# A change to a kernel

A Trainium2 kernel in Tile for eight cores. Each change is traced through the code before it is run; then its result is given, and at the end why.

## The inputs

From the reference program:

~~~python
D_MODEL = 1024
BATCH = 1
SEQ = 256
DEPTH = 2
N_A_LAYERS = DEPTH // 2
N_B_LAYERS = DEPTH - N_A_LAYERS
A_CHUNK = 128
A_GROUPS = 8
A_WIDTH = 2 * D_MODEL
A_GROUP_DIM = A_WIDTH // A_GROUPS
B_HEADS = 16
B_HEAD_DIM = D_MODEL // B_HEADS
B_BLOCK = 256
B_TOPK = 3
B_QCHUNK = 32
N_EXPERTS = 64
TOP_K = 8
N_GROUPS = 8
TOPK_GROUPS = 4
EXPERT_DIM = 256
SHARED_DIM = 256
ROUTED_SCALE = 2.5
MOE_ROW_BLOCK = 128
RMS_EPS = 1e-6
LN_EPS = 1e-5
NEG_INF = -1e30
kernel_name = 'hybrid_gmlp_moba_moe_yoco'
_drawn_inputs = setup_float32
def setup_float32(seed: int = 0) -> dict:
    key = jax.random.key(0)
    ks = jax.random.split(key, 32)
    f32 = jnp.float32
    def nrm(k, shape, s):
        return jax.random.normal(k, shape, f32) * s
    D = D_MODEL
    return {
        'x': nrm(ks[0], (BATCH, SEQ, D), 1.0),
        'c': nrm(ks[1], (BATCH, D), 1.0),
        'ada_w': nrm(ks[2], (DEPTH, D, 6 * D), 0.2 * D ** -0.5),
        'ada_b': nrm(ks[3], (DEPTH, 6 * D), 0.02),
        'norm_mix': 1.0 + nrm(ks[4], (DEPTH, D), 0.02),
        'norm_ffn': 1.0 + nrm(ks[5], (DEPTH, D), 0.02),
        'a_w_in': nrm(ks[6], (N_A_LAYERS, D, 2 * A_WIDTH), D ** -0.5),
        'a_b_in': nrm(ks[7], (N_A_LAYERS, 2 * A_WIDTH), 0.02),
        'a_ln_g': 1.0 + nrm(ks[8], (N_A_LAYERS, A_WIDTH), 0.02),
        'a_ln_b': nrm(ks[9], (N_A_LAYERS, A_WIDTH), 0.02),
        'a_w_s': nrm(ks[10], (N_A_LAYERS, A_GROUPS, A_CHUNK, A_CHUNK), 0.5 * A_CHUNK ** -0.5),
        'a_b_s': 1.0 + nrm(ks[11], (N_A_LAYERS, A_GROUPS, A_CHUNK), 0.02),
        'a_w_out': nrm(ks[12], (N_A_LAYERS, A_WIDTH, D), A_WIDTH ** -0.5),
        'kv_norm': 1.0 + nrm(ks[13], (D,), 0.02),
        'kv_ada_w': nrm(ks[14], (D, 2 * D), 0.2 * D ** -0.5),
        'kv_ada_b': nrm(ks[15], (2 * D,), 0.02),
        'kv_w_k': nrm(ks[16], (D, D), D ** -0.5),
        'kv_w_v': nrm(ks[17], (D, D), D ** -0.5),
        'b_w_q': nrm(ks[18], (N_B_LAYERS, D, D), D ** -0.5),
        'b_w_o': nrm(ks[19], (N_B_LAYERS, D, D), D ** -0.5),
        'moe_router': nrm(ks[20], (DEPTH, D, N_EXPERTS), D ** -0.5),
        'moe_bias': nrm(ks[21], (DEPTH, N_EXPERTS), 0.01),
        'moe_w_gate': nrm(ks[22], (DEPTH, N_EXPERTS, D, EXPERT_DIM), D ** -0.5),
        'moe_w_up': nrm(ks[23], (DEPTH, N_EXPERTS, D, EXPERT_DIM), D ** -0.5),
        'moe_w_down': nrm(ks[24], (DEPTH, N_EXPERTS, EXPERT_DIM, D), EXPERT_DIM ** -0.5),
        'sh_w_gate': nrm(ks[25], (DEPTH, D, SHARED_DIM), D ** -0.5),
        'sh_w_up': nrm(ks[26], (DEPTH, D, SHARED_DIM), D ** -0.5),
        'sh_w_down': nrm(ks[27], (DEPTH, SHARED_DIM, D), SHARED_DIM ** -0.5),
        'final_norm': 1.0 + nrm(ks[28], (D,), 0.02),
    }
def setup_float32(seed=0):
    import zlib
    import numpy as np
    out = dict(_drawn_inputs(seed))
    spreads = {}
    factors = {'norm_mix': 8.0,
     'norm_ffn': 3.374,
     'a_b_in': 8.0,
     'a_ln_g': 8.0,
     'a_ln_b': 8.0,
     'a_b_s': 8.0,
     'kv_norm': 8.0,
     'kv_ada_w': 3.145,
     'kv_ada_b': 8.0,
     'final_norm': 2.739}
    for name, (base, spread) in spreads.items():
        noise = np.random.default_rng([zlib.crc32(name.encode()), seed]).standard_normal(out[name].shape)
        drawn = base * np.exp(spread * noise) if base else spread * noise
        out[name] = __import__('jax').numpy.asarray(drawn.astype(out[name].dtype))
    for name, factor in factors.items():
        out[name] = (out[name] * factor).astype(out[name].dtype)
    return out
def setup_inputs():
    return {k: jnp.asarray(v).astype(jnp.bfloat16) for k, v in setup_float32(0).items()}
~~~

## The kernel

This version passes the check below.

~~~python
from contextlib import ExitStack
from concourse import mybir, bass
BF = mybir.dt.bfloat16
F16 = mybir.dt.float16
F32 = mybir.dt.float32
AF = mybir.ActivationFunctionType
ALU = mybir.AluOpType
AX = mybir.AxisListType
W = ("core_a", "core_b", "hbm")
G = [list(range(8))]
NEXP = 9
def input_shard_spec():
    return {
        "c": (None, W),
        "ada_w": (None, W, None),
        "kv_ada_w": (W, None),
        "a_ln_g": (None, W),
        "a_ln_b": (None, W),
        "a_w_s": (None, W, None, None),
        "a_b_s": (None, W, None),
        "a_w_out": (None, W, None),
        "kv_w_k": (None, W),
        "kv_w_v": (None, W),
        "b_w_q": (None, None, W),
        "b_w_o": (None, W, None),
        "moe_w_gate": (None, W, None, None),
        "moe_w_up": (None, W, None, None),
        "moe_w_down": (None, W, None, None),
        "sh_w_gate": (None, None, W),
        "sh_w_up": (None, None, W),
        "sh_w_down": (None, W, None),
    }
def kernel(tc, ins, outs):
    nc = tc.nc
    es = ExitStack()
    with es:
        cst = es.enter_context(tc.tile_pool(name="cst", bufs=1))
        exp = es.enter_context(tc.tile_pool(name="exp", bufs=NEXP))
        wk = es.enter_context(tc.tile_pool(name="wk", bufs=2))
        ps = es.enter_context(tc.tile_pool(name="ps", bufs=4, space=bass.MemoryType.PSUM))
        pacc = es.enter_context(tc.tile_pool(name="pacc", bufs=1, space=bass.MemoryType.PSUM))
        tiles = {}
        def T(shape, dt, name):
            if name not in tiles:
                tiles[name] = cst.tile(shape, dt, name=name)
            return tiles[name]
        def bank(name):
            return ps.tile([128, 512], F32, name=name, tag="bk")
        def bankh(name, dt=F16):
            return ps.tile([128, 1024], dt, name=name, tag="bk")
        def accs(name):
            return [pacc.tile([128, 512], F32, name=f"{name}{i}", tag=f"acc{i}") for i in range(4)]
        adaA_d = T([128, 8, 16], F32, "adaA_d")
        adaB_d = T([128, 8, 32], F32, "adaB_d")
        adaC_d = T([128, 8, 64], F32, "adaC_d")
        bn_d = T([128, 8, 12], F32, "bn_d")
        wt_d = [T([8, 8, 32], F16, f"wt_d{l}") for l in range(2)]
        XB = T([128, 4, 2048], F16, "XB")
        XD = T([128, 1, 2048], F16, "XD")
        def xv_(t, i):
            return t[:, i, :].rearrange("p (a b) -> p a b", a=8)
        ag_d = [xv_(XB, 0), xv_(XB, 1), xv_(XB, 0)]
        rs_d = [xv_(XB, 2), xv_(XB, 3), xv_(XB, 2), xv_(XD, 0)]
        fin_d = XB[0:32].rearrange("p a b -> p (a b)").bitcast(BF).rearrange("p (r d) -> p r d", r=8)
        shared = [adaA_d, adaB_d, adaC_d, bn_d, *wt_d, XB, XD]
        cc = es.enter_context(tc.collective(replica_groups=G, shared_outs=[t[:] for t in shared], sems=14))
        es.enter_context(tc.manual_schedule())
        semi = iter(cc.sems)
        def xchg(dst, src, **kw):
            s = next(semi)
            inc = cc.remote_dma_broadcast_einops(dst, src, remote_sem=s, **kw)
            cc.wait_inc(s, inc, acquire=[dst])
        def send(dst, src, **kw):
            s = next(semi)
            inc = cc.remote_dma_broadcast_einops(dst, src, remote_sem=s, **kw)
            return lambda: cc.wait_inc(s, inc, acquire=[dst])
        def ag(dst, src):
            xchg(dst, src, repeat="R p f -> S p R f")
        def agk(dst, src):
            xchg(dst.rearrange("p k (r t) -> p k r t", r=8), src, repeat="R p k f -> S p k R f")
        def a2a(dst, src):
            xchg(dst, src, rearrange="R p S f -> S p R f")
        SYNC = mybir.DependencyInfo(mybir.DependencyClass.Sync, mybir.DependencyReason.DATA)
        gates = []
        def gate(inst):
            gates.append(inst)
        def bulk(out, in_):
            i = nc.sync.dma_start(out=out, in_=in_)
            for g in gates:
                tc.add_manual_dep(i.ins, g.ins.name, SYNC, reason="pace")
            gates.clear()
            return i
        def warm(n, w=None):
            if n:
                p = bank(f"p_warm{len(warm_n)}")
                warm_n.append(1)
                for j in range(n):
                    nc.tensor.matmul(out=p[:, 0:128], lhsT=onesb[:], rhs=onesb[:], start=True, stop=True)
        warm_n = []
        early = [exp.tile([128, 6144], BF, name=f"early{i}", tag="ex") for i in range(2)]
        adw = exp.tile([128, 6144], BF, name="adw0", tag="ex")
        adw_src = ins["ada_w"][0]
        crow = T([1, 128], BF, "crow")
        bulk(crow[:], ins["c"][:, :])
        xt = early[0][:, 0:2048].rearrange("p (t d) -> p t d", t=2)
        xsrc = ins["x"][0].rearrange("(t p) d -> p t d", p=128)
        bulk(xt[:, 0, :], xsrc[:, 0, :])
        bulk(xt[:, 1, :], xsrc[:, 1, :])
        bulk(adw[:, 0:2048], adw_src[:, 0:2048])
        vec1 = T([128, 128], BF, "vec1")
        nc.scalar.dma_start(out=vec1[0:96, :], in_=ins["ada_b"].rearrange("l (r c) -> (l r) c", c=128))
        nc.scalar.dma_start(out=vec1[96:112, :], in_=ins["norm_mix"].rearrange("l (r c) -> (l r) c", c=128))
        nc.scalar.dma_start(out=vec1[112:128, :], in_=ins["norm_ffn"].rearrange("l (r c) -> (l r) c", c=128))
        pid_sp = nc.sync.partition_id()
        w_in = ins["a_w_in"][0].rearrange("(k p) n -> p k n", p=128)
        winu = early[1][:, 0:2048].rearrange("p (k n) -> p k n", k=8)
        winv = early[1][:, 2048:4096].rearrange("p (k n) -> p k n", k=8)
        wout = early[1][:, 4096:6144].rearrange("p (k n) -> p k n", k=2)
        bvrow = T([1, 256], BF, "bvrow")
        bulk(winv, w_in[:, :, bass.ds(pid_sp * 256 + 2048, 256)])
        bulk(bvrow[:], ins["a_b_in"][:, bass.ds(pid_sp * 256 + 2048, 256)])
        vec2 = T([38, 128], BF, "vec2")
        wsr = T([128, 128], BF, "wsr")
        bsrow = T([1, 128], BF, "bsrow")
        Lb = T([128, 256], BF, "Lb")
        xo = T([32, 1024], BF, "ob")
        bulk(wsr[:], ins["a_w_s"][0, 0])
        bulk(bsrow[:], ins["a_b_s"][0])
        bulk(Lb[:], ins["a_ln_b"][0:1, :].broadcast_to([128, 256]))
        b_in = ins["a_b_in"][0].rearrange("(r c) -> r c", c=128)
        bulk(vec2[36:38, :], b_in[bass.ds(pid_sp * 2, 2), :])
        bulk(vec2[32:34, :], ins["a_ln_g"][0].rearrange("(r c) -> r c", c=128))
        bulk(vec2[34:36, :], ins["a_ln_b"][0].rearrange("(r c) -> r c", c=128))
        bulk(vec2[0:16, :], ins["kv_ada_b"].rearrange("(r c) -> r c", c=128))
        bulk(vec2[16:24, :], ins["kv_norm"].rearrange("(r c) -> r c", c=128))
        bulk(vec2[24:32, :], ins["final_norm"].rearrange("(r c) -> r c", c=128))
        rt, mbias, shg, shu, shd = [], [], [], [], []
        for l in range(2):
            rt.append(T([128, 8, 64], BF, f"rt{l}"))
            mbias.append(T([32, 64], BF, f"mb{l}"))
            shg.append(T([128, 8, 32], BF, f"shg{l}"))
            shu.append(T([128, 8, 32], BF, f"shu{l}"))
            shd.append(T([32, 1024], BF, f"shd{l}"))
        def load_moe_small(l):
            bulk(rt[l][:], ins["moe_router"][l].rearrange("(k p) n -> p k n", p=128))
            bulk(mbias[l][:], ins["moe_bias"][l : l + 1, :].broadcast_to([32, 64]))
            bulk(shg[l][:], ins["sh_w_gate"][l].rearrange("(k p) n -> p k n", p=128))
            bulk(shu[l][:], ins["sh_w_up"][l].rearrange("(k p) n -> p k n", p=128))
            bulk(shd[l][:], ins["sh_w_down"][l])
        later = {}
        wts = [[], []]
        def stream():
            for l in range(2):
                for e in range(8):
                    t = exp.tile([128, 6144], BF, name=f"ex{l}{e}", tag="ex")
                    g = t[:, 0:2048].rearrange("p (k f) -> p k f", k=8)
                    u = t[:, 2048:4096].rearrange("p (k f) -> p k f", k=8)
                    d = t[:, 4096:6144].rearrange("p (f n) -> p f n", f=2)
                    wts[l].append((g, u, d))
                    yield bulk(g, ins["moe_w_gate"][l, e].rearrange("(k p) f -> p k f", p=128))
                    yield bulk(u, ins["moe_w_up"][l, e].rearrange("(k p) f -> p k f", p=128))
                    yield bulk(d, ins["moe_w_down"][l, e].rearrange("(f p) n -> p f n", p=128))
                if l == 0:
                    adw1 = exp.tile([128, 6144], BF, name="adw1", tag="ex")
                    later["ada"] = adw1
                    yield bulk(adw1[:, 0:2048], ins["ada_w"][1][:, 0:2048])
                    yield bulk(adw1[:, 2048:4096], ins["ada_w"][1][:, 2048:4096])
                    yield bulk(adw1[:, 4096:6144], ins["ada_w"][1][:, 4096:6144])
                    at = exp.tile([128, 6144], BF, name="attw", tag="ex")
                    later["kv"] = at[:, 0:2048]
                    yield bulk(at[:, 0:2048], ins["kv_ada_w"][:, :])
                    for j, (nm, src) in enumerate((("q", ins["b_w_q"][0]), ("k", ins["kv_w_k"]), ("v", ins["kv_w_v"]))):
                        t = at[:, 2048 + j * 1024 : 3072 + j * 1024].rearrange("p (k n) -> p k n", k=8)
                        later[nm] = t
                        yield bulk(t, src.rearrange("(k p) n -> p k n", p=128))
                    later["o"] = at[:, 5120:6144]
                    load_moe_small(1)
                    yield bulk(at[:, 5120:6144], ins["b_w_o"][0])
        st = stream()
        def feed(n):
            for _ in range(n):
                next(st, None)
        ident = T([128, 128], F16, "ident")
        identb = T([128, 128], BF, "identb")
        onesb = T([128, 128], BF, "onesb")
        one_row = T([1, 128], BF, "one_row")
        epsc = T([128, 1], F32, "epsc")
        mhalf = T([128, 2], F32, "mhalf")
        cmask = T([128, 128], BF, "cmask")
        sel = T([8, 8, 128], F16, "sel")
        nc.scalar.preload_act_table(AF.Gelu_apprx_tanh)
        nc.gpsimd.memset(ident[:], 0.0)
        nc.gpsimd.affine_select(out=ident[:], in_=ident[:], compare_op=ALU.not_equal, fill=1.0, base=0, pattern=[[-1, 128]], channel_multiplier=1)
        nc.vector.memset(onesb[:], 1.0)
        nc.vector.memset(one_row[:], 1.0)
        nc.vector.memset(epsc[:], 1e-6)
        nc.vector.memset(mhalf[:], -0.5)
        nc.vector.tensor_copy(out=identb[:], in_=ident[:])
        p = bank("p_c")
        nc.tensor.matmul(out=p[:, 0:1], lhsT=crow[:], rhs=one_row[:, 0:1], start=True, stop=True)
        cth = T([128, 1], F32, "cth")
        ccol = T([128, 1], F32, "ccol")
        csil = T([128, 1], F16, "csil")
        nc.vector.tensor_copy(out=ccol[:], in_=p[:, 0:1])
        nc.scalar.activation(out=cth[:], in_=ccol[:], func=AF.Tanh, scale=0.5)
        nc.vector.tensor_scalar(out=cth[:], in0=cth[:], scalar1=0.5, scalar2=0.5, op0=ALU.mult, op1=ALU.add)
        nc.vector.tensor_mul(out=csil[:], in0=cth[:], in1=ccol[:])
        warm(38)
        po = T([128, 8, 8, 32], F16, "po")
        jv = po[:].rearrange("p a b c -> p (a b c)").bitcast(BF)
        ssx = T([128, 2], F32, "ssx")
        rsx = T([128, 2], F32, "rsx")
        nc.scalar.activation(out=jv[:, 0:1024], in_=xt[:, 0, :], func=AF.Square, accum_out=ssx[:, 0:1])
        nc.vector.scalar_tensor_tensor(out=jv[:, 1024:2048], in0=xt[:, 1, :], scalar=1.0, in1=xt[:, 1, :], op0=ALU.mult, op1=ALU.mult, accum_out=ssx[:, 1:2])
        nc.vector.tensor_scalar(out=rsx[:], in0=ssx[:], scalar1=1.0 / 1024, scalar2=1e-6, op0=ALU.mult, op1=ALU.add)
        nc.gpsimd.tensor_tensor(out=rsx[:], in0=rsx[:], in1=mhalf[:], op=ALU.pow)
        def ada_part(dst_sb, wtile, c0, n, o0=0):
            p = bank(f"p_ada{c0}_{o0}")
            for j in range(n):
                nc.tensor.matmul(out=p[:, j : j + 1], lhsT=wtile[:, (c0 + j) * 128 : (c0 + j + 1) * 128], rhs=csil[:], start=True, stop=True)
            return nc.vector.tensor_copy(out=dst_sb[:, o0 : o0 + n], in_=p[:, 0:n])
        adaA_s = T([128, 16], F32, "adaA_s")
        gate(ada_part(adaA_s, adw, 0, 16))
        ag(adaA_d[:], adaA_s[:])
        bulk(winu, w_in[:, :, bass.ds(pid_sp * 256, 256)])
        bulk(adw[:, 2048:4096], adw_src[:, 2048:4096])
        dg = T([128, 2, 128], F16, "dg")
        for t in range(2):
            nc.vector.tensor_scalar(out=dg[:, t, :], in0=ident[:], scalar1=rsx[:, t : t + 1], scalar2=None, op0=ALU.mult)
        pv1 = bankh("p_v1", BF)
        nc.tensor.transpose(out=pv1[:, 0:128], in_=vec1[:], identity=identb[:])
        vc = T([128, 166], F32, "vc")
        nc.vector.tensor_copy(out=vc[:, 0:128], in_=pv1[:, 0:128])
        V2 = 128
        px = accs("px")
        def pxv(k):
            return px[k // 2][:, (k % 2) * 256 : (k % 2) * 256 + 256]
        KO = [0, 4, 1, 5, 2, 6, 3, 7]
        for k in KO:
            for t in range(2):
                nc.tensor.matmul(out=pxv(k)[:, t * 128 : (t + 1) * 128], lhsT=xt[:, t, k * 128 : (k + 1) * 128], rhs=dg[:, t, :], start=True, stop=True)
        warm(14)
        mod = T([128, 112], F32, "mod")
        def ada_sum(dst, c0, n, parts):
            t = wk.tile([128, 64], F32, name=f"as{c0}", tag="adas")
            nc.vector.tensor_reduce(out=t[:, 0:n], in_=dst[:].rearrange("p r c -> p c r"), axis=AX.X, op=ALU.add)
            for a, b0, m in parts:
                nc.vector.tensor_add(out=mod[:, c0 + a : c0 + a + m], in0=t[:, a : a + m], in1=vc[:, b0 : b0 + m])
        ada_sum(adaA_d, 0, 16, [(0, 0, 16)])
        Amix = T([128, 8], F32, "Amix")
        nc.vector.scalar_tensor_tensor(out=Amix[:], in0=mod[:, 8:16], scalar=1.0, in1=vc[:, 96:104], op0=ALU.add, op1=ALU.mult)
        h0 = early[0][:, 2048:4096].bitcast(F16).rearrange("p (t d) -> p t d", t=8)
        for k in KO:
            if k < 4:
                nc.vector.tensor_scalar(out=h0[:, k, :], in0=pxv(k), scalar1=Amix[:, k : k + 1], scalar2=mod[:, k : k + 1], op0=ALU.mult, op1=ALU.add)
            else:
                nc.scalar.activation(out=h0[:, k, :], in_=pxv(k), func=AF.Identity, scale=Amix[:, k : k + 1], bias=mod[:, k : k + 1])
        wT = T([128, 128], BF, "wT")
        p = bankh("p_ws", BF)
        nc.tensor.transpose(out=p[:, 0:128], in_=wsr[:], identity=identb[:])
        nc.vector.tensor_copy(out=wT[:], in_=p[:, 0:128])
        nc.gpsimd.affine_select(out=wT[:], in_=wT[:], compare_op=ALU.is_ge, fill=0.0, base=0, pattern=[[1, 128]], channel_multiplier=-1)
        ea = wk.tile([128, 2, 8, 128], BF, name="ea", tag="oh", bufs=1)[:].rearrange("p a b c -> p (a b c)")
        eb = wk.tile([128, 8, 256], F16, name="eb", tag="ohT", bufs=1)[:].rearrange("p a b -> p (a b)")
        v = ea[:, 0:1024].bitcast(F32).rearrange("p (a b) -> p a b", a=2)
        bst = T([128, 2, 6], F32, "bst")
        pg = [bank(f"p_gv{t}") for t in range(2)]
        for i, k in enumerate(KO):
            for t in range(2):
                nc.tensor.matmul(out=pg[t][:, 0:256], lhsT=h0[:, k, t * 128 : (t + 1) * 128], rhs=winv[:, k, :], start=(i == 0), stop=False)
        for t in range(2):
            nc.tensor.matmul(out=pg[t][:, 0:256], lhsT=one_row[:], rhs=bvrow[:], start=False, stop=True)
        for t in range(2):
            nc.scalar.activation(out=v[:, t, :], in_=pg[t][:, 0:256], func=AF.Gelu_apprx_tanh)
            gb = nc.vector.bn_stats(out=bst[:, t, :], in_=v[:, t, :])
        ag(bn_d[:], bst[:].rearrange("p a b -> p (a b)"))
        gate(gb)
        bulk(adw[:, 4096:6144], adw_src[:, 4096:6144])
        bulk(wout, ins["a_w_out"][0].rearrange("(d p) n -> p d n", p=128))
        bulk(xo[:], ins["x"][0, bass.ds(pid_sp * 32, 32), :])
        load_moe_small(0)
        nc.tensor.transpose(out=pv1[:, 128:166], in_=vec2[:], identity=identb[0:38, 0:38])
        nc.vector.tensor_copy(out=vc[:, 128:166], in_=pv1[:, 128:166])
        u = ea[:, 1024:1536].bitcast(F16).rearrange("p (a b) -> p a b", a=2)
        for d in range(2):
            p = bank(f"p_gu{d}")
            for k in range(8):
                nc.tensor.matmul(out=p[:, 0:256], lhsT=winu[:, k, d * 128 : (d + 1) * 128], rhs=h0[:, k, :], start=(k == 0), stop=(k == 7))
            nc.scalar.activation(out=u[:, d, :], in_=p[:, 0:256], func=AF.Gelu_apprx_tanh, bias=vc[:, V2 + 36 + d : V2 + 37 + d])
        Cb = eb[:, 0:512].bitcast(F32).rearrange("p (a b) -> p a b", a=2)
        p = bank("p_cb")
        for d in range(2):
            nc.tensor.matmul(out=p[:, d * 128 : (d + 1) * 128], lhsT=Lb[:, d * 128 : (d + 1) * 128], rhs=wT[:], start=True, stop=False)
            nc.tensor.matmul(out=p[:, d * 128 : (d + 1) * 128], lhsT=one_row[:], rhs=bsrow[:], start=False, stop=True)
        nc.scalar.copy(out=Cb.rearrange("p a b -> p (a b)"), in_=p[:, 0:256])
        nc.scalar.preload_act_table_set("natural_log_exp_and_others")
        vn = ea[:, 1536:2048].bitcast(F16).rearrange("p (a b) -> p a b", a=2)
        mv = T([128, 2, 2], F32, "mv")
        rs2 = T([128, 2], F32, "rs2")
        for t in range(2):
            nc.vector.bn_aggr(out=mv[:, t, :], in_=bn_d[:, :, t * 6 : (t + 1) * 6])
        nc.vector.tensor_scalar(out=rs2[:], in0=mv[:, :, 1], scalar1=1e-5, scalar2=None, op0=ALU.add)
        nc.gpsimd.tensor_tensor(out=rs2[:], in0=rs2[:], in1=mhalf[:], op=ALU.pow)
        for t in range(2):
            nc.vector.tensor_scalar(out=vn[:, t, :], in0=v[:, t, :], scalar1=mv[:, t, 0:1], scalar2=rs2[:, t : t + 1], op0=ALU.subtract, op1=ALU.mult)
        psv = [bank(f"p_sv{d}") for d in range(2)]
        warm(10)
        for t in range(2):
            for d in range(2):
                nc.tensor.matmul(out=psv[d][:, t * 128 : (t + 1) * 128], lhsT=vn[:, t, d * 128 : (d + 1) * 128], rhs=wT[:], start=True, stop=True)
        y = eb[:, 512:1024].rearrange("p (a b) -> p a b", a=2)
        for d in range(2):
            tmp = wk.tile([128, 2, 128], F32, name=f"svt{d}", tag="svt")
            nc.vector.scalar_tensor_tensor(
                out=tmp[:], in0=psv[d][:, 0:256].rearrange("p (a b) -> p a b", a=2), scalar=vc[:, V2 + 32 + d : V2 + 33 + d],
                in1=Cb[:, d : d + 1, :].broadcast_to([128, 2, 128]), op0=ALU.mult, op1=ALU.add)
            nc.vector.tensor_mul(out=y[:, d, :], in0=tmp[:].rearrange("p a b -> p (a b)"), in1=u[:, d, :])
        adaB_s = T([128, 32], F32, "adaB_s")
        gB = ada_part(adaB_s, adw, 16, 32)
        ag(adaB_d[:], adaB_s[:])
        gate(gB)
        feed(1)
        def evac_gate(acc, gcol, dst, between=None):
            sm = next(semi)
            inc = 0
            for half in range(2):
                last = {}
                for j in (0, 2, 1, 3):
                    D = half * 4 + j
                    o = po[:, :, D, :]
                    i = acc[D // 2][:, (D % 2) * 256 : (D % 2) * 256 + 256].rearrange("p (s t) -> p s t", s=8)
                    if j < 2:
                        last[0] = nc.vector.tensor_scalar(out=o, in0=i, scalar1=mod[:, gcol + D : gcol + D + 1], scalar2=None, op0=ALU.mult)
                    else:
                        last[1] = nc.scalar.activation(out=o, in_=i, func=AF.Copy, scale=mod[:, gcol + D : gcol + D + 1])
                inc += cc.remote_dma_broadcast_einops(
                    dst[:, :, half * 128 : half * 128 + 128], po[:, :, half * 4 : half * 4 + 4, :].rearrange("p s k t -> p s (k t)"),
                    remote_sem=sm, rearrange="R p S f -> S p R f")
            if between is not None:
                between()
            cc.wait_inc(sm, inc, acquire=[dst])
            gate(last[0])
            gate(last[1])
        xT_cur = [None]
        def exchange(dst, i, wn=13):
            def total():
                p = bank(f"p_rs{i}")
                nc.tensor.matmul(out=p[:, 0:256], lhsT=ident32[:], rhs=xT_cur[0][:].rearrange("p k t -> p (k t)"), start=True, stop=False)
                warm(wn)
                for r in range(8):
                    nc.tensor.matmul(out=p[:, 0:256], lhsT=ident[:], rhs=dst[:, r, :], start=False, stop=(r == 7))
                x2 = T([128, 8, 32], F32, f"xT{i % 2}")
                xT_cur[0] = x2
                xps[0] = p
            return total
        xps = [None]
        ident32 = T([128, 128], F32, "ident32")
        nc.vector.tensor_copy(out=ident32[:], in_=ident[:])
        acc = accs("acc_g")
        for d in range(2):
            for D in range(8):
                nc.tensor.matmul(out=acc[D // 2][:, (D % 2) * 256 : (D % 2) * 256 + 256], lhsT=wout[:, d, D * 128 : (D + 1) * 128], rhs=y[:, d, :], start=(d == 0 and D % 2 == 0), stop=(d == 1), skip_group_check=True)
        xT = T([128, 8, 32], F32, "xT1")
        p = bankh("p_xo", BF)
        for k in range(8):
            nc.tensor.transpose(out=p[:, k * 32 : (k + 1) * 32], in_=xo[:, k * 128 : (k + 1) * 128], identity=identb[0:32, 0:32])
        ada_sum(adaB_d, 16, 32, [(0, 16, 32)])
        Affn = [T([128, 8], F32, f"Affn{l}") for l in range(2)]
        evac_gate(acc, 16, rs_d[0])
        warm(20)
        s0 = exchange(rs_d[0], 0, 3)
        nc.vector.tensor_copy(out=xT[:].rearrange("p k t -> p (k t)"), in_=p[:, 0:256])
        nc.vector.scalar_tensor_tensor(out=Affn[0][:], in0=mod[:, 32:40], scalar=1.0, in1=vc[:, 112:120], op0=ALU.add, op1=ALU.mult)
        xT_cur[0] = xT
        nc.gpsimd.memset(sel[:], 0.0)
        nc.gpsimd.affine_select(out=sel[:], in_=sel[:], compare_op=ALU.not_equal, fill=1.0, base=0, pattern=[[-1, 8], [0, 128]], channel_multiplier=1)
        nc.gpsimd.memset(cmask[:], 0.0)
        nc.gpsimd.affine_select(out=cmask[:], in_=cmask[:], compare_op=ALU.is_ge, fill=-1e30, base=0, pattern=[[-1, 128]], channel_multiplier=1)
        feed(4)
        def bck(col):
            return col.unsqueeze(2).broadcast_to([128, 8, 32])
        def norm_mod(i, A, B):
            x, xp = xT_cur[0], xps[0]
            xpv = xp[:, 0:256].rearrange("p (k t) -> p k t", k=8)
            sq = wk.tile([128, 8, 32], BF, name=f"sq{i}", tag="sq")
            nc.scalar.activation(out=sq[:].rearrange("p k t -> p (k t)"), in_=xp[:, 0:256], func=AF.Square)
            p = bank(f"p_ss{i}")
            warm(5)
            for k in range(8):
                nc.tensor.matmul(out=p[:, 0:32], lhsT=onesb[:], rhs=sq[:, k, :], start=(k == 0), stop=(k == 7))
            rs = wk.tile([128, 32], F32, name=f"rs{i}", tag="rsr")
            src = x
            if A is not None:
                src = wk.tile([128, 8, 32], F32, name=f"nm{i}", tag="nm", bufs=1)
                nc.vector.tensor_mul(out=src[:], in0=xpv, in1=bck(A))
            nc.vector.tensor_copy(out=x[:], in_=xpv)
            nc.scalar.activation(out=rs[:], in_=p[:, 0:32], func=AF.Ln, scale=1.0 / 1024, bias=epsc[:])
            nc.scalar.activation(out=rs[:], in_=rs[:], func=AF.Exp, scale=-0.5)
            warm(12)
            h = T([128, 8, 32], F16, "hn")
            rb = rs[:].unsqueeze(1).broadcast_to([128, 8, 32])
            if B is None:
                gate(nc.vector.tensor_mul(out=h[:], in0=src[:], in1=rb))
                return h, None
            t2 = wk.tile([128, 8, 32], F32, name=f"nm2{i}", tag="nm2", bufs=1)
            nc.vector.tensor_mul(out=t2[:], in0=src[:], in1=rb)
            gate(nc.vector.tensor_add(out=h[:], in0=t2[:], in1=bck(B)))
            h32 = wk.tile([128, 8, 32], F32, name=f"h32{i}", tag="h32", bufs=1)
            hlo = wk.tile([128, 8, 32], F16, name=f"hlo{i}", tag="hlo", bufs=1)
            nc.vector.tensor_add(out=h32[:], in0=t2[:], in1=bck(B))
            nc.vector.tensor_sub(out=hlo[:], in0=h32[:], in1=h[:])
            return h, hlo
        def route(l, h, hlo):
            pr = bank(f"p_rt{l}")
            for i, part in enumerate((h, hlo)):
                for k in range(8):
                    nc.tensor.matmul(out=pr[0:32, 0:64], lhsT=part[:, k, :], rhs=rt[l][:, k, :], start=(i == 0 and k == 0), stop=(i == 1 and k == 7))
            warm(8)
            th = T([32, 64], F32, "th_")
            nc.scalar.activation(out=th[:], in_=pr[0:32, 0:64], func=AF.Tanh, scale=0.5)
            c2 = T([32, 64], F32, "c2_")
            s2 = T([32, 64], F32, "s2_")
            nc.vector.tensor_add(out=c2[:], in0=th[:], in1=b2s[l][:])
            nc.gpsimd.tensor_scalar(out=s2[:], in0=th[:], scalar1=1.0, scalar2=None, op0=ALU.add)
            m1 = T([32, 8], F32, "m1_")
            m2 = T([32, 8], F32, "m2_")
            eq = T([32, 8, 8], F32, "eq_")
            c2g = c2[:].rearrange("p (g e) -> p g e", e=8)
            nc.vector.tensor_reduce(out=m1[:], in_=c2g, axis=AX.X, op=ALU.max)
            nc.vector.tensor_tensor(out=eq[:], in0=c2g, in1=m1[:].unsqueeze(2).broadcast_to([32, 8, 8]), op=ALU.is_equal)
            nc.vector.scalar_tensor_tensor(out=eq[:], in0=eq[:], scalar=-1e30, in1=c2g, op0=ALU.mult, op1=ALU.add)
            nc.vector.tensor_reduce(out=m2[:], in_=eq[:], axis=AX.X, op=ALU.max)
            nc.vector.tensor_add(out=m1[:], in0=m1[:], in1=m2[:])
            Wm = T([32, 64], F32, "Wm_")
            mx = T([32, 2, 8], F32, "mx_")
            pen = T([32, 8], F32, "pen_")
            den = T([32, 1], F32, "den_")
            nc.vector.max(out=mx[:, 0, :], in_=m1[:])
            nc.vector.tensor_scalar(out=pen[:], in0=m1[:], scalar1=mx[:, 0, 3:4], scalar2=1.0, op0=ALU.is_ge, op1=ALU.subtract)
            nc.vector.scalar_tensor_tensor(out=c2g, in0=pen[:].unsqueeze(2).broadcast_to([32, 8, 8]), scalar=1e30, in1=c2g, op0=ALU.mult, op1=ALU.add)
            nc.vector.max(out=mx[:, 1, :], in_=c2[:])
            nc.vector.scalar_tensor_tensor(out=Wm[:], in0=c2[:], scalar=mx[:, 1, 7:8], in1=s2[:], op0=ALU.is_ge, op1=ALU.mult, accum_out=den[:])
            nc.vector.reciprocal(out=den[:], in_=den[:])
            Wl = T([32, 64], F16, "Wl_")
            nc.vector.tensor_scalar(out=Wl[:], in0=Wm[:], scalar1=den[:], scalar2=2.5, op0=ALU.mult, op1=ALU.mult)
            return Wl
        def send_w(l, Wl):
            p = bankh(f"p_wt{l}")
            for S in range(8):
                nc.tensor.transpose(out=p[0:8, S * 32 : (S + 1) * 32], in_=Wl[:, S * 8 : (S + 1) * 8], identity=ident[0:32, 0:32])
            wts_s = T([8, 8, 32], F16, "wts_")
            g = nc.vector.tensor_copy(out=wts_s[:].rearrange("p a b -> p (a b)"), in_=p[0:8, 0:256])
            a2a(wt_d[l][:], wts_s[:])
            gate(g)
            return wt_d[l][:].rearrange("p a b -> p (a b)")
        def prep_moe(l):
            nc.gpsimd.tensor_scalar(out=b2s[l][:], in0=mbias[l][:], scalar1=2.0, scalar2=1.0, op0=ALU.mult, op1=ALU.add)
        one8 = T([8, 1], F32, "one8")
        nc.vector.memset(one8[:], 1.0)
        iota1 = T([128, 128], F16, "iota1")
        nc.gpsimd.iota(iota1[:], [[1, 128]], base=1, channel_multiplier=0, allow_small_or_imprecise_dtypes=True)
        slot1 = T([128, 1], F32, "slot1")
        nc.gpsimd.iota(slot1[:], [[0, 1]], base=1, channel_multiplier=1, allow_small_or_imprecise_dtypes=True)
        b2s = [T([32, 64], F32, f"b2_{l}") for l in range(2)]
        def moe(l, agd, rsd, i, more1, more2):
            h, hlo = norm_mod(i, Affn[l][:], mod[:, 48 * l + 24 : 48 * l + 32])
            agk(agd, h[:])
            hv = agd
            nc.scalar.preload_act_table(AF.Silu)
            more1()
            Wl = route(l, h, hlo)
            p = bank(f"p_sh{l}")
            for j, w in enumerate((shg[l], shu[l])):
                for k in range(8):
                    nc.tensor.matmul(out=p[0:32, j * 256 : (j + 1) * 256], lhsT=w[:, k, :], rhs=hv[:, k], start=(k == 0), stop=(k == 7))
            sga = T([32, 256], F16, "sga_")
            sact = T([32, 256], F16, "sact_")
            nc.scalar.activation(out=sga[:], in_=p[0:32, 0:256], func=AF.Silu)
            htok = po[:].rearrange("p a b c -> p (a b c)").rearrange("p (t d) -> p t d", t=2)
            for t in range(2):
                ph = bankh(f"p_ht{l}{t}")
                for k in range(8):
                    nc.tensor.transpose(out=ph[:, k * 128 : (k + 1) * 128], in_=hv[:, k, t * 128 : (t + 1) * 128], identity=ident[:])
                if t == 0:
                    WT = send_w(l, Wl)
                    more2()
                nc.scalar.copy(out=htok[:, t, :], in_=ph[:])
            nc.vector.tensor_mul(out=sact[:], in0=sga[:], in1=p[0:32, 256:512])
            selT = T([8, 256], F32, "selT_")
            cum = T([8, 256], F32, "cum_")
            pos = T([8, 256], F16, "pos_")
            nc.vector.tensor_scalar(out=selT[:], in0=WT, scalar1=0.0, scalar2=None, op0=ALU.is_gt)
            nc.vector.tensor_tensor_scan(out=cum[:], data0=one8[:].broadcast_to([8, 256]), data1=selT[:], initial=0.0, op0=ALU.mult, op1=ALU.add)
            nc.vector.tensor_mul(out=pos[:], in0=cum[:], in1=selT[:])
            pt = T([128, 2, 8], F16, "pt_")
            cnt = T([1, 8], mybir.dt.int32, "cnt_")
            oh = wk.tile([128, 2, 8, 128], BF, name=f"oh{l}", tag="oh", bufs=1)
            def one_hot(es_, n):
                for t in range(2):
                    nc.vector.tensor_tensor(
                        out=oh[:, t, es_, :], in0=iota1[:].unsqueeze(1).broadcast_to([128, n, 128]),
                        in1=pt[:, t, es_].unsqueeze(2).broadcast_to([128, n, 128]), op=ALU.is_equal)
            a0 = wk.tile([128, 2, 256], F16, name=f"a0{l}", tag="a0", bufs=1)
            for f in range(2):
                pp = bank(f"p_d0{l}{f}")
                for j in range(2):
                    for k in range(8):
                        nc.tensor.matmul(out=pp[:, j * 256 : (j + 1) * 256], lhsT=wts[l][0][j][:, k, f * 128 : (f + 1) * 128], rhs=hv[:, k], start=(k == 0), stop=(k == 7))
                sg = wk.tile([128, 256], F16, name=f"sgd{l}{f}", tag="sg")
                nc.scalar.activation(out=sg[:], in_=pp[:, 0:256], func=AF.Silu)
                if f == 0:
                    nc.vector.tensor_mul(out=a0[:, 0, :], in0=sg[:], in1=pp[:, 256:512])
                    p = bankh(f"p_pt{l}")
                    for t in range(2):
                        nc.tensor.transpose(out=p[:, t * 8 : (t + 1) * 8], in_=pos[:, t * 128 : (t + 1) * 128], identity=ident[0:8, 0:8])
                    pn = bank(f"p_cnt{l}")
                    nc.tensor.matmul(out=pn[0:1, 0:8], lhsT=cum[:, 255:256], rhs=ident32[0:8, 0:8], start=True, stop=True)
                    nc.vector.tensor_copy(out=pt[:].rearrange("p a b -> p (a b)"), in_=p[:, 0:16])
                    nc.vector.tensor_scalar(out=cnt[:], in0=pn[0:1, 0:8], scalar1=1.0, scalar2=128.0, op0=ALU.max, op1=ALU.min)
                    one_hot(slice(1, 3), 2)
            sgl, ppl = sg, pp
            acc = accs(f"acc{l}")
            for D in range(8):
                nc.tensor.matmul(out=acc[D // 2][:, (D % 2) * 256 : (D % 2) * 256 + 256], lhsT=shd[l][:, D * 128 : (D + 1) * 128], rhs=sact[:], start=(D % 2 == 0), stop=False, skip_group_check=True)
            nc.vector.tensor_mul(out=a0[:, 1, :], in0=sgl[:], in1=ppl[:, 256:512])
            one_hot(slice(3, 8), 5)
            pw0 = bank(f"p_w0{l}")
            nc.tensor.matmul(out=pw0[:, 0:256], lhsT=sel[:, 0, :], rhs=WT, start=True, stop=True)
            for f in range(2):
                nc.vector.tensor_mul(out=a0[:, f, :], in0=a0[:, f, :], in1=pw0[:, 0:256])
            regs = [nc.tensor.shape_register(e) for e in range(8)]
            def load_counts():
                _, vals = nc.values_load_multi_w_load_instructions(
                    cnt[:], engines=[mybir.EngineType.PE], min_val=1, max_val=128,
                    skip_runtime_bounds_check_because="the counts are clamped to 1..128 right before")
                for e in range(8):
                    nc.tensor.move_shape([regs[e]], [[(1, vals[e])]])
            def by_count(ap, e, on=True):
                return ap.shape_from_register(regs[e]) if on else ap
            ohT = wk.tile([128, 8, 256], F16, name=f"ohT{l}", tag="ohT", bufs=1)
            def scatter_matrix(e):
                p = bank(f"p_oT{l}{e}")
                nc.tensor.matmul(out=p[:, 0:256], lhsT=sel[:, e, :], rhs=pos[:], start=True, stop=True)
                nc.tensor.matmul(out=p[:, 256:512], lhsT=sel[:, e, :], rhs=WT, start=True, stop=True)
                wb = wk.tile([128, 256], F16, name=f"wb{l}{e}", tag="wb")
                nc.scalar.copy(out=wb[:], in_=p[:, 256:512])
                nc.vector.scalar_tensor_tensor(out=ohT[:, e, :], in0=p[:, 0:256], scalar=slot1[:], in1=wb[:], op0=ALU.is_equal, op1=ALU.mult)
            def gather(e):
                xg = wk.tile([128, 8, 128], BF, name=f"xg{l}{e}", tag="xg")
                for half in range(2):
                    p = bank(f"p_xg{l}{e}{half}")
                    for kk in range(4):
                        k = half * 4 + kk
                        o = p[:, kk * 128 : (kk + 1) * 128]
                        nc.tensor.matmul(out=o, lhsT=htok[:, 0, k * 128 : (k + 1) * 128], rhs=oh[:, 0, e, :], start=True, stop=False, skip_group_check=True)
                        nc.tensor.matmul(out=by_count(o, e, e > 1), lhsT=htok[:, 1, k * 128 : (k + 1) * 128], rhs=by_count(oh[:, 1, e, :], e, e > 1), start=False, stop=True, skip_group_check=True)
                    d = xg[:, half * 4 : half * 4 + 4, :].rearrange("p a b -> p (a b)")
                    if half:
                        nc.vector.tensor_copy(out=d, in_=p[:])
                    else:
                        nc.scalar.copy(out=d, in_=p[:])
                return xg
            def gu(e, xg):
                a = wk.tile([128, 2, 128], F16, name=f"act{l}{e}", tag="act")
                pp = bank(f"p_gu{l}{e}")
                for j in range(2):
                    for f in range(2):
                        o = pp[:, (j * 2 + f) * 128 : (j * 2 + f + 1) * 128]
                        w = wts[l][e][j]
                        nc.tensor.matmul(out=o, lhsT=w[:, 0, f * 128 : (f + 1) * 128], rhs=xg[:, 0, :], start=True, stop=False, skip_group_check=True)
                        for k in range(1, 8):
                            nc.tensor.matmul(out=o.shape_from_register(regs[e]), lhsT=w[:, k, f * 128 : (f + 1) * 128], rhs=xg[:, k, :].shape_from_register(regs[e]), start=False, stop=(k == 7), skip_group_check=True)
                sg = wk.tile([128, 256], F16, name=f"sg{l}{e}", tag="sg")
                nc.scalar.activation(out=sg[:], in_=pp[:, 0:256], func=AF.Silu)
                nc.vector.tensor_mul(out=a[:].rearrange("p a b -> p (a b)"), in0=sg[:], in1=pp[:, 256:512])
                return a
            def down(e, a):
                y = wk.tile([128, 1024], F16, name=f"y{l}{e}", tag="y")
                for half in range(2):
                    p = bank(f"p_y{l}{e}{half}")
                    for f in range(2):
                        nc.tensor.matmul(out=p[:], lhsT=a[:, f, :], rhs=wts[l][e][2][:, f, half * 512 : (half + 1) * 512], start=(f == 0), stop=(f == 1))
                    if half:
                        nc.vector.tensor_copy(out=y[:, 512:1024], in_=p[:])
                    else:
                        nc.scalar.copy(out=y[:, 0:512], in_=p[:])
                return y
            def combine(e, y):
                for D in range(8):
                    nc.tensor.matmul(out=acc[D // 2][:, (D % 2) * 256 : (D % 2) * 256 + 256], lhsT=y[:, D * 128 : (D + 1) * 128], rhs=ohT[:, e, :], start=False, stop=(e == 7), skip_group_check=True)
            xgs, acts, ys = {}, {}, {}
            for step in range(1, 11):
                if step < 8:
                    xgs[step] = gather(step)
                    if step == 1:
                        load_counts()
                    scatter_matrix(step)
                if step == 1:
                    for D in range(8):
                        for f in range(2):
                            nc.tensor.matmul(out=acc[D // 2][:, (D % 2) * 256 : (D % 2) * 256 + 256], lhsT=wts[l][0][2][:, f, D * 128 : (D + 1) * 128], rhs=a0[:, f, :], start=False, stop=False, skip_group_check=True)
                if 1 <= step - 1 < 8:
                    acts[step - 1] = gu(step - 1, xgs[step - 1])
                if 1 <= step - 2 < 8:
                    ys[step - 2] = down(step - 2, acts[step - 2])
                if l == 0 and step == 2:
                    feed(5)
                if 1 <= step - 3:
                    combine(step - 3, ys[step - 3])
                if step == 8:
                    mid_hook(l)
            nc.scalar.preload_act_table_set("natural_log_exp_and_others")
            evac_gate(acc, 48 * l + 40, rsd, mid_hook2 if l == 0 else None)
            return exchange(rsd, i)
        prep_moe(0)
        s0()
        Aq = T([128, 8], F32, "Aq")
        Akv = T([128, 8], F32, "Akv")
        B16 = T([128, 16], F16, "B16")
        qb = T([128, 3], F32, "qb")
        wf = {}
        def mid_hook(l):
            if l:
                return
            adaC_s = T([128, 64], F32, "adaC_s")
            ada_part(adaC_s, later["ada"], 0, 48)
            ada_part(adaC_s, later["kv"], 0, 16, 48)
            adaC_w.append(send(adaC_d[:], adaC_s[:], repeat="R p f -> S p R f"))
        adaC_w = []
        def mid_hook2():
            adaC_w[0]()
            ada_sum(adaC_d, 48, 64, [(0, 48, 48), (48, V2, 16)])
            nc.vector.scalar_tensor_tensor(out=Affn[1][:], in0=mod[:, 80:88], scalar=1.0, in1=vc[:, 120:128], op0=ALU.add, op1=ALU.mult)
            nc.vector.scalar_tensor_tensor(out=Aq[:], in0=mod[:, 56:64], scalar=1.0, in1=vc[:, 104:112], op0=ALU.add, op1=ALU.mult)
            nc.vector.scalar_tensor_tensor(out=Akv[:], in0=mod[:, 104:112], scalar=1.0, in1=vc[:, V2 + 16 : V2 + 24], op0=ALU.add, op1=ALU.mult)
            nc.vector.tensor_copy(out=B16[:, 0:8], in_=mod[:, 48:56])
            nc.vector.tensor_copy(out=B16[:, 8:16], in_=mod[:, 96:104])
            p = bank("p_qb")
            for j, (nm, b0) in enumerate((("q", 0), ("k", 8), ("v", 8))):
                for k in range(8):
                    nc.tensor.matmul(out=p[:, j : j + 1], lhsT=later[nm][:, k, :], rhs=B16[:, b0 + k : b0 + k + 1], start=(k == 0), stop=(k == 7))
            nc.vector.tensor_copy(out=qb[:], in_=p[:, 0:3])
            prep_moe(1)
        s1 = moe(0, ag_d[0], rs_d[1], 1, lambda: feed(2), lambda: feed(20))
        feed(3)
        s1()
        xnn, _ = norm_mod(2, None, None)
        wait_xn = send(ag_d[1].rearrange("p k (r t) -> p k r t", r=8), xnn[:], repeat="R p k f -> S p k R f")
        for nm in ("q", "k", "v"):
            wf[nm] = later[nm].bitcast(F16)
        nc.vector.tensor_mul(out=wf["q"], in0=later["q"], in1=Aq[:].unsqueeze(2).broadcast_to([128, 8, 128]))
        nc.gpsimd.tensor_mul(out=wf["k"], in0=later["k"], in1=Akv[:].unsqueeze(2).broadcast_to([128, 8, 128]))
        for k in range(8):
            nc.scalar.activation(out=wf["v"][:, k, :], in_=later["v"][:, k, :], func=AF.Copy, scale=Akv[:, k : k + 1])
        wait_xn()
        feed(7)
        xv = ag_d[1]
        qk = {}
        for j, nm in enumerate(("q", "k")):
            p = bank(f"p_{nm}")
            for k in range(8):
                nc.tensor.matmul(out=p[:, 0:256], lhsT=wf[nm][:, k, :], rhs=xv[:, k], start=(k == 0), stop=(k == 7))
            t = T([128, 256], F16, f"{nm}T")
            if j:
                nc.scalar.activation(out=t[:], in_=p[:, 0:256], func=AF.Identity, bias=qb[:, j : j + 1])
            else:
                nc.vector.tensor_scalar(out=t[:], in0=p[:, 0:256], scalar1=qb[:, j : j + 1], scalar2=0.125, op0=ALU.add, op1=ALU.mult)
            qk[nm] = t
        vt = T([128, 2, 128], F16, "vt")
        p = bank("p_vt")
        for t in range(2):
            for k in range(8):
                nc.tensor.matmul(out=p[:, t * 128 : (t + 1) * 128], lhsT=xv[:, k, 128 * t : 128 * t + 128], rhs=wf["v"][:, k, :], start=(k == 0), stop=(k == 7))
        pacc_a = accs("att")
        nmx = T([128, 4], F32, "nmx")
        den = T([128, 4], F32, "dens")
        combos = [(0, 0), (1, 0), (0, 1), (1, 1)]
        Ps, PTs = {}, {}
        for c, (hh, qt) in enumerate(combos):
            n = 128 * (qt + 1)
            sl = slice(hh * 64, hh * 64 + 64)
            pS = pacc_a[c]
            nc.tensor.matmul(out=pS[:, 0:n], lhsT=qk["q"][sl, qt * 128 : (qt + 1) * 128], rhs=qk["k"][sl, 0:n], start=True, stop=False, skip_group_check=True)
            nc.tensor.matmul(out=pS[:, n - 128 : n], lhsT=identb[:], rhs=cmask[:], start=False, stop=True, skip_group_check=True)
            nc.vector.tensor_reduce(out=nmx[:, c : c + 1], in_=pS[:, 0:n], axis=AX.X, op=ALU.max, negate=True)
            P = wk.tile([128, 256], F16, name=f"P{c}", tag="P", bufs=4)
            nc.scalar.activation(out=P[:, 0:n], in_=pS[:, 0:n], func=AF.Exp, bias=nmx[:, c : c + 1], accum_out=den[:, c : c + 1])
            Ps[c] = P
        nc.scalar.copy(out=vt[:].rearrange("p a b -> p (a b)"), in_=p[:, 0:256])
        pts = {}
        for c, (hh, qt) in enumerate(combos):
            n = 128 * (qt + 1)
            P = Ps[c]
            nc.vector.reciprocal(out=den[:, c : c + 1], in_=den[:, c : c + 1])
            nc.vector.tensor_scalar(out=P[:, 0:n], in0=P[:, 0:n], scalar1=den[:, c : c + 1], scalar2=None, op0=ALU.mult)
            pt = bankh(f"p_pt{c}")
            for j in range(qt + 1):
                nc.tensor.transpose(out=pt[:, j * 128 : (j + 1) * 128], in_=P[:, j * 128 : (j + 1) * 128], identity=ident[:])
            PT = wk.tile([128, 256], F16, name=f"PT{c}", tag="PT", bufs=4)
            PTs[c], pts[c] = PT, pt
            if c < 2:
                nc.scalar.copy(out=PT[:, 0:n], in_=pt[:, 0:n])
        nc.vector.tensor_copy(out=PTs[2][:], in_=pts[2][:, 0:256])
        nc.scalar.copy(out=PTs[3][:], in_=pts[3][:, 0:256])
        po_o = pacc_a[0]
        for c, (hh, qt) in enumerate(combos):
            sl = slice(hh * 64, hh * 64 + 64)
            for j in range(qt + 1):
                nc.tensor.matmul(out=po_o[sl, qt * 128 : (qt + 1) * 128], lhsT=vt[:, j, sl], rhs=PTs[c][:, j * 128 : (j + 1) * 128], start=(j == 0), stop=(j == qt), skip_group_check=True)
        oT = T([128, 256], F16, "oT")
        nc.vector.tensor_scalar(out=oT[:], in0=po_o[:, 0:256], scalar1=qb[:, 2:3], scalar2=None, op0=ALU.add)
        acc = accs("acc_o")
        for D in range(8):
            nc.tensor.matmul(out=acc[D // 2][:, (D % 2) * 256 : (D % 2) * 256 + 256], lhsT=later["o"][:, D * 128 : (D + 1) * 128], rhs=oT[:], start=True, stop=True)
        evac_gate(acc, 48 + 16, rs_d[2])
        feed(3)
        exchange(rs_d[2], 2)()
        s3 = moe(1, ag_d[2], rs_d[3], 3, lambda: feed(2), lambda: feed(100))
        gates.clear()
        s3()
        o, _ = norm_mod(4, vc[:, V2 + 24 : V2 + 32], None)
        p = bankh("p_fin")
        for k in range(8):
            nc.tensor.transpose(out=p[0:32, k * 128 : (k + 1) * 128], in_=o[:, k, :], identity=ident[:])
        ob = T([32, 1024], BF, "ob")
        nc.vector.tensor_copy(out=ob[:], in_=p[0:32, :])
        ag(fin_d, ob[:])
        nc.sync.dma_start(out=outs[0][0].rearrange("(r p) d -> p r d", p=32), in_=fin_d)
~~~

## The check

Each version is built for the chip and then run in the instruction-level simulator with its race detector on. The run must end, and the outputs must be finite and agree with the reference within bounds. A version can fail by a data race, a semaphore race, a deadlock, NaN or inf, wrong values, a read of memory that it has not written, or a refusal by the build. The simulator fills memory that was never written with NaN and refuses most reads of bytes that still belong to an earlier tile. Tile gives a tile its slot at its first write; tiles of one tag take their slots in the order in which the code first writes them, while other ready work may be reordered; a deadlock over slots is found when the kernel is built.

## Change 1, to the kernel above

~~~diff
--- before.py
+++ after.py
@@ -604,14 +604,14 @@
                 if 1 <= step - 2 < 8:
                     ys[step - 2] = down(step - 2, acts[step - 2])
                 if l == 0 and step == 2:
-                    feed(5)
+                    feed(4)
                 if 1 <= step - 3:
                     combine(step - 3, ys[step - 3])
                 if step == 8:
                     mid_hook(l)
             nc.scalar.preload_act_table_set("natural_log_exp_and_others")
             evac_gate(acc, 48 * l + 40, rsd, mid_hook2 if l == 0 else None)
-            return exchange(rsd, i)
+            return exchange(rsd, i, 45 if l == 0 else 13)
         prep_moe(0)
         s0()
         Aq = T([128, 8], F32, "Aq")
@@ -635,16 +635,16 @@
             nc.vector.scalar_tensor_tensor(out=Akv[:], in0=mod[:, 104:112], scalar=1.0, in1=vc[:, V2 + 16 : V2 + 24], op0=ALU.add, op1=ALU.mult)
             nc.vector.tensor_copy(out=B16[:, 0:8], in_=mod[:, 48:56])
             nc.vector.tensor_copy(out=B16[:, 8:16], in_=mod[:, 96:104])
-            p = bank("p_qb")
-            for j, (nm, b0) in enumerate((("q", 0), ("k", 8), ("v", 8))):
-                for k in range(8):
-                    nc.tensor.matmul(out=p[:, j : j + 1], lhsT=later[nm][:, k, :], rhs=B16[:, b0 + k : b0 + k + 1], start=(k == 0), stop=(k == 7))
-            nc.vector.tensor_copy(out=qb[:], in_=p[:, 0:3])
             prep_moe(1)
         s1 = moe(0, ag_d[0], rs_d[1], 1, lambda: feed(2), lambda: feed(20))
-        feed(3)
+        feed(4)
         s1()
         xnn, _ = norm_mod(2, None, None)
+        p = bank("p_qb")
+        for j, (nm, b0) in enumerate((("q", 0), ("k", 8), ("v", 8))):
+            for k in range(8):
+                nc.tensor.matmul(out=p[:, j : j + 1], lhsT=later[nm][:, k, :], rhs=B16[:, b0 + k : b0 + k + 1], start=(k == 0), stop=(k == 7))
+        nc.vector.tensor_copy(out=qb[:], in_=p[:, 0:3])
         wait_xn = send(ag_d[1].rearrange("p k (r t) -> p k r t", r=8), xnn[:], repeat="R p k f -> S p k R f")
         for nm in ("q", "k", "v"):
             wf[nm] = later[nm].bitcast(F16)
~~~

### Trace

1. The hunks, in order.
   - `feed(5)` becomes `feed(4)` inside `moe`, at `l == 0 and step == 2`. It touches the position of the generator `stream()`, and so the sync-queue loads, the `exp` tiles and whatever plain statements sit between two yields.
   - `return exchange(rsd, i)` becomes `exchange(rsd, i, 45 if l == 0 else 13)`. It touches the count of warm matmuls into a `bk` bank while `p_rs1` is open.
   - The `p_qb` block leaves `mid_hook2`. It touches one `bk` bank, `later["q"/"k"/"v"]`, `B16` and `qb`.
   - `feed(3)` becomes `feed(4)` after `moe(0, ...)`. It touches the generator position.
   - The `p_qb` block returns after `norm_mod(2, None, None)` and before the `send` of `xnn`.

2. Generator position, numbered by yields. Layer 0 gives 8 experts times 3 loads, items 1 to 24. Then `adw1` gives 25, 26 and 27, `kv` is 28, and q, k, v are 29, 30, 31. `yield bulk(at[:, 5120:6144], ins["b_w_o"][0])` is 32, and layer 1 begins at 33.
   Feeds before step 2: `feed(1)` after `gate(gB)` gives 1, `feed(4)` after the `cmask` lines gives 5, `more1` is `feed(2)` for 7, and `more2` is `feed(20)` for 27. `more2` runs once, under `if t == 0`. Entering step 2 the generator is parked after item 27 in both versions.
   Old code: `feed(5)` reaches 32. New code: `feed(4)` reaches 31, parked at the yield of the v load.
   After the layer the old code goes 32 + 3 = 35 and the new code 31 + 4 = 35, so later feeds meet the same items.

3. What sits between yield 31 and yield 32? On resumption the q/k/v loop ends and these lines run: `later["o"] = at[:, 5120:6144]`, then `load_moe_small(1)`, then the item 32 load. So item 32 carries more than the `b_w_o` load. It carries the router, bias and shared weights of layer 1: `rt[1]`, `mbias[1]`, `shg[1]`, `shu[1]`, `shd[1]`. With the change all of these are written only in the `feed(4)` after `moe(0, ...)` returns.

4. Which reads of those names come before that feed?
   - `later["ada"]` and `later["kv"]` are read by `mid_hook(0)` at step 8. They were set at items 25 and 28, so both names exist and their loads are issued by step 2. Closed.
   - `later["o"]` is read at `acc_o`, after the attention part and after the new `feed(4)`. Closed.
   - `rt[1]` is read by `route(1, ...)`, and `shg[1]`, `shu[1]`, `shd[1]` are read inside `moe(1, ...)`. All are later than the feed. Closed.
   - `mbias[1]` is read by `prep_moe(1)`: `nc.gpsimd.tensor_scalar(out=b2s[l][:], in0=mbias[l][:], ...)`. The call stays as the last line of `mid_hook2`, which the diff keeps.

5. When does `mid_hook2` run? `evac_gate(acc, 48 * l + 40, rsd, mid_hook2 if l == 0 else None)` executes `between()` inside `moe(0, ...)`, before its `cc.wait_inc`, and before `moe` returns. The new `feed(4)` is after `s1 = moe(0, ...)`. So code order is: step 2 (item 31), steps 3 to 10, `mid_hook2` with `prep_moe(1)`, then item 32 with `load_moe_small(1)`.

6. Could anything else have written `mbias[1]` earlier? It is made by `T([32, 64], BF, f"mb{l}")`, tile `mb1`, in pool `cst`. Its only writer is `bulk(mbias[l][:], ins["moe_bias"][l : l + 1, :].broadcast_to([32, 64]))` in `load_moe_small`. The call with 0 writes `mb0` alone. No memset touches `mb1`, and `T` under that name is called once. Thus the GpSimd instruction reads 32 partitions of 64 bf16 values that no earlier instruction has written.
   Might the scheduler place the load first? The kernel is under `tc.manual_schedule()`, and dependencies are tracked from access history in code order. A load traced after the read is a write-after-read, which is ordered behind the read rather than in front of it. Nothing gives the read a writer to wait for, so no schedule lets it see the bias.

7. Is the failure perhaps only a NaN later on? `b2s[1]` would next feed `nc.vector.tensor_add(out=c2[:], in0=th[:], in1=b2s[l][:])` in `route(1, ...)`. Before that, the GpSimd instruction itself reads a tile that has no first write, hence no written bytes and, by the slot rule, no slot. The read is met first; spoiled routing would be a consequence.

8. The moved `p_qb` block. Operands: stationary `later[nm][:, k, :]` is [128, 128] bf16, moving `B16` is [128, 1] F16, output is one column of a bank; all unchanged. `B16` is still written by the two copies in `mid_hook2`, before the block. The in-place folds come next: `wf[nm] = later[nm].bitcast(F16)` followed by `tensor_mul(out=wf["q"], ...)`. In the new place the matmuls still precede those overwrites, so the write-after-read keeps them on unscaled weights. `qb` is first read in the q evacuation, after the copy. Closed by `nc.vector.tensor_copy(out=qb[:], in_=p[:, 0:3])` preceding `wait_xn()`.
   Accumulation: each column j finishes its 8 matmuls before column j + 1 opens. The Trainium skill's PSUM page says that the first matmul of a group clears bits over the whole bank, not data; a closed column keeps its sum. Closed.

9. The `bk` banks (4 slots). Under `s1()` the order is `p_rs1`, then a warm bank. `norm_mod(2, ...)` takes another warm bank, `p_ss2` and another warm bank. `p_rs1` is last read by `nc.vector.tensor_copy(out=x[:], in_=xpv)`; the second warm bank may reuse an older slot and the next `p_qb` follows that. The name `p` at that point is rebound to `p_q` in the next loop, and `norm_mod` keeps its own `p`. No cycle appears, since each occupant's readers precede the next first write in code.

10. Warm count 45. `warm(wn)` writes columns 0 to 127 of its own bank with `start=True` each time, inside the open group of `p_rs1`. Tiles live at the same time occupy different banks, so the clear cannot reach `p_rs1`. The partial sum of `ident32` survives. Only time changes.

11. The `exp` slots. Item 32 writes into `attw`, already allocated at item 28; items 33 to 35 first-write `ex10`, as in the old order. Moving the `o` load one feed later leaves the order of first writes in tag `ex` alone. Gates collected meanwhile attach to the first bulk after them, here the `rt1` load, and those instructions precede it. No backward edge arises.

12. Weighing. The bank, slot and fold questions close. The one fault found holds on every schedule: parking at item 31 delays `load_moe_small(1)` past `prep_moe(1)`, which reads `mb1` with no prior writer. The forecast is a read of never-written memory, ahead of any NaN that could follow in layer 1 routing.

Verdict before the run: it reads memory that it has not written, or goes out of bounds (chance of passing: 3 in 100).

### Result

The version read memory that it had not written, or went out of bounds.

~~~text
concourse.bass_interp.WorkerFailure: Worker process crashed during simulation: 1 (exit code 1), 2 (exit code 1), 3 (exit code 1), 4 (exit code 1), 5 (exit code 1), 6 (exit code 1), 7 (exit code 1), 8 (exit code 1)
Worker 1 raised RuntimeError: Attempt to read data for sbuf tensor mb1_159 (id: 31) accessed memory that's uninitialized
(The other workers' errors are in this exception's `raised`, and on stderr.)
~~~

## Trying a fix

Steps 5 and 6 found this fault: worker 1's uninitialized sbuf tensor mb1_159 (id: 31) is the tile mb1, read by prep_moe(1) before item 32's load_moe_small(1). The repair moves prep_moe(1) behind that load, keeping both feed(4) calls.

~~~diff
--- before.py
+++ after.py
@@ -636,5 +636,4 @@
             nc.vector.tensor_copy(out=B16[:, 0:8], in_=mod[:, 48:56])
             nc.vector.tensor_copy(out=B16[:, 8:16], in_=mod[:, 96:104])
-            prep_moe(1)
         s1 = moe(0, ag_d[0], rs_d[1], 1, lambda: feed(2), lambda: feed(20))
         feed(4)
@@ -655,4 +654,5 @@
         wait_xn()
         feed(7)
+        prep_moe(1)
         xv = ag_d[1]
         qk = {}
~~~

The mb1 load is now traced in feed(4) after moe(0, ...), ahead of prep_moe(1), and b2s[1] is still written before route(1, ...). The Pool instruction waits for a load gated only on earlier layer 0 work, so no cycle appears. No tile or bank is added. The remaining risk is a second fault hidden by the early stop, in the moved p_qb block or the 45 warm matmuls; steps 8 to 10 hold against that. Chance of passing: 93 in 100.

The patched version passed the check.

The pass confirms that `prep_moe(1)` reads `mb1` behind its load and that the moved `p_qb` block, both `feed(4)` calls and the 45 warm matmuls are accepted together; no hunk was tested alone, and the patched version was not run on a chip. The patch cures the fault. It gives up the early place of `prep_moe(1)` between the evacuation's sends and its wait; its result is first needed in `route(1, ...)`. The load could instead be moved earlier in `stream()`; that was not run.

## Why change 1 failed

The rule comes from the code and the message: a read traced before its writer has nothing to wait for, and a read of unwritten SBUF such as this `tensor_scalar`'s is refused. Before the change, `feed(5)` at step 2 resumed the generator past the v load and so ran `load_moe_small(1)` before `mid_hook2`; nothing else put the load of the bias ahead of its reader.

On a chip (not run) the checker's refusal is absent, but `b2s[1]` would be formed from whatever SBUF held, since a load traced later cannot supply it. Layer 1 expert selection would then likely be wrong.

The trace in hindsight. The forecast was right, and by the real cause. Steps 3, 5 and 6 decided it. The counts 27, 31, 32 and 35 hold on recount. One aside in step 7 is not borne out: it says that `mb1` had no slot, yet the build completed and the message reports a read of that tile's uninitialized memory; the verdict does not rest on it.

Step 6 leaned on the scheduler keeping code order for a read before its writer, and the message agrees with that. The first result tests steps 8 to 11 only as far as the build, which found no deadlock over slots, because the simulation stopped at the read of `mb1`. The patched version keeps the moved `p_qb` block, the 45 warm matmuls and the feed split, so its pass settles those together for the check.

To carry over. When a change shifts how far a load generator is advanced, list the loads that it yields and also the plain statements between its yields, such as `load_moe_small(1)`, and check that each tile they write is still written in code order before its first reader, callbacks included.
